# Transformer trunk with two attentions, a dense feed-forward and routed experts

A Trainium2 kernel in raw Bass, and a series of changes to it. Each change is traced through the code, then its result is given.

The kernel streams weight units through a ring of SBUF slots; for each unit the scalar engine writes a rounded high part into `w_hi`, and the vector and GpSimd engines write the remainder into `w_lo`. The tensor engine multiplies each pair of split operands with three matmuls (`mm3`), and `hi_made`, `lo_made_dve`, `lo_made_pool` and `used` order the three split slots between engines. Attention runs over 16 heads as a software pipeline whose stages trail each other by the `_LAG` constants, and `spread` transposes the results and splits them for the next projection. A router then picks two of eight experts per token, and the expert pass runs over gathered tokens, with a second pass guarded by `flag` for an expert that has more than 128 tokens. All engines run their own streams, and hand-written semaphore counts are the only ordering between them.

## The inputs

The reference program's inputs, by name, type and shape:

~~~text
x: float32 [1, 256, 1024]
a_norm: float32 [1, 1024]
a_w_in: float32 [1, 1024, 3656]
a_w_out: float32 [1, 1024, 1024]
kv_norm: float32 [1024]
w_kv: float32 [1024, 2064]
b_f: float32 [16]
b_norm: float32 [1, 1024]
b_w_q: float32 [1, 1024, 1024]
b_w_out: float32 [1, 1024, 1024]
ffn_norm: float32 [2, 1024]
dense_w_gate_up: float32 [1, 1024, 5632]
dense_w_down: float32 [1, 2816, 1024]
moe_router: float32 [1, 1024, 8]
moe_w_gate_up: float32 [1, 8, 1024, 5632]
moe_w_down: float32 [1, 8, 2816, 1024]
final_norm: float32 [1024]
~~~

## The kernel

This version passes the check below. Parts that the changes do not touch are left out, as marked.

~~~python
from contextlib import ExitStack
import numpy as np
import concourse.bass as bass
from concourse import mybir
F32 = mybir.dt.float32
F32R = mybir.dt.float32r
I32 = mybir.dt.int32
ALU = mybir.AluOpType
ACT = mybir.ActivationFunctionType
AX_X = mybir.AxisListType.X
P = 128
SEQ = 256
D = 1024
HEADS = 16
HD = 64
IDX_HEADS = 8
F = 2816
EXPERTS = 8
CHUNK = 64
TOPK = 64
EPS = 1e-6
T = SEQ // P
KC = D // P
FB = F // 256
HALF = 512
UNIT = 4 * HALF
A_TAIL = HD + IDX_HEADS
LOG = P + SEQ
BLOCKS = [
# ... lines 30 to 36 left out
WIDTH = {"tail_a": A_TAIL, "tail_f": HEADS, "router": EXPERTS}
B_A, B_OUT_A, B_Q, B_KV, B_OUT_B, B_ROUTER = range(0, 8), range(8, 10), range(10, 12), range(12, 17), range(17, 19), 19
B_FORGET = B_KV[2]
SPREAD_BEHIND = {B_OUT_A[-1]: 2, B_Q[-1]: 4, B_OUT_B[-1]: 6}
NORM_BEHIND = {B_OUT_A[-1]: 1, B_OUT_B[-1]: 3}
BEFORE_ATTENTION = (B_A[-1], B_KV[-1])
BEFORE_ROUTING = (B_OUT_B[-1], B_ROUTER)
SPREAD_A, SPREAD_B = 1, 5
FFN_UNITS = 3 * FB
def first_unit(b):
    before = sum(1 if BLOCKS[i][0] in WIDTH else 2 for i in range(b))
    return before + (FFN_UNITS if b >= B_Q[0] else 0)
DENSE_U = first_unit(9) + 2
PRE = first_unit(B_ROUTER) + 1
MOE_UNITS = EXPERTS * FFN_UNITS
RING_PRE = 6
RING = 11
SPLIT = 3
TURN_LAG, PV_LAG, OUT_LAG, SPREAD_LAG = 1, 2, 2, 4
STEPS = HEADS + SPREAD_LAG
AHEAD = 3
ROUTE_EXP, ROUTE_CHOSEN, ROUTE_STEPS = 5, 9, 17
ZEROED = 4
NEG = -1e30
TAKEN = -3e38
def unit_words(u):
    for b, (kind, _) in enumerate(BLOCKS):
        if kind in WIDTH and first_unit(b) == u:
            return KC * WIDTH[kind]
    return UNIT
def gate_up_unit(b, half):
    return 3 * b - (1 if b else 0) + half
def down_unit(b, blocks=FB):
    return 3 * b + (4 if b < blocks - 1 else 2)
# ... lines 71 to 74 left out
def dve_part(words):
    return (words * 21 // 32) // 8 * 8
# ... lines 77 to 83 left out
def trunk(nc, x, pre_stream, moe_stream, gain_cols, final_norm, b_f, consts, out):
    with ExitStack() as ctx:
        def sb(name, shape, dt=F32):
            return ctx.enter_context(nc.sbuf_tensor(name, shape, dt))
        def sem(name):
            return ctx.enter_context(nc.semaphore(name))
# ... lines 90 to 106 left out
        ps = ctx.enter_context(nc.psum_tensor("ps", [P, 8, HALF], F32))
# ... lines 108 to 187 left out
        def raw_slot(u):
            if u < PRE:
                return u % RING_PRE, u // RING_PRE + 1
            m = u - PRE
            s = m % RING
            return s, (sum(1 for v in range(PRE) if v % RING_PRE == s)) + m // RING + 1
# ... lines 194 to 197 left out
        SPREAD = [0, None, 1, 3, 2, None, 4]
# ... lines 199 to 208 left out
        TURNING = [b for b, (kind, _) in enumerate(BLOCKS) if kind.startswith(("rope", "copy", "tail_a"))]
        ROPING = [b for b, (kind, _) in enumerate(BLOCKS) if kind.startswith(("rope", "tail_a"))]
        TURNED = T * len(TURNING)
        def norm_of(b):
            return None if BLOCKS[b][0] == "res" else 0 if b in B_A else 2 if b < B_ROUTER else 3
        def rstd_of(b, t):
            return rstd[:, 2 * norm_of(b) + t:2 * norm_of(b) + t + 1]
        def spread_bank(s, j):
            return 2 + j % 2 if s in (SPREAD_A, SPREAD_B) else 6 + j % 2 if s == 4 else 4 + j % 2 if s == 2 else 4 + j
        def spread_round(n):
            first = 1 + SPREAD_LAG
            return (n - first) // 2 if n >= first and (n - first) % 2 == 0 else None
        def round_chunks(s):
            return 1 if s in (SPREAD_A, SPREAD_B) else 2
        def round_no(s, j):
            return sum(KC // round_chunks(i) for i in range(s)) + j + 1
        def chunks_of(s, j):
            return range(j * round_chunks(s), (j + 1) * round_chunks(s))
        def turn_no(b, t):
            return T * TURNING.index(b) + t + 1
        def rope_no(b, t):
            return T * ROPING.index(b) + t + 1
        def evict_of(b, t):
            return block_evict[T * b + t]
        def bank_of(b, t):
            return ((b + (b >= B_Q[0])) % 2) * 2 + t
        TAILS = [b for b, (kind, _) in enumerate(BLOCKS) if kind in WIDTH]
        def gate_bank(b, t):
            return (6 if b == 0 else 4) + t
        def block_ready(eng, b, t):
            if t == 0:
                eng.wait_ge(tile0_done, b + 1)
            else:
                eng.wait_ge(used, units_of(b)[-1] + 1)
        def moe_used(eng, it, m):
            eng.wait_ge(used, it * (2 * FFN_UNITS) + (PRE + m + 1))
        def units_of(b):
            n = 1 if BLOCKS[b][0] in WIDTH else 2
            return range(first_unit(b), first_unit(b) + n)
        block = ctx.enter_context(nc.Block())
        @block.sync
        def _(sp):
# ... lines 251 to 269 left out
            for m in range(RING):
# ... lines 271 to 274 left out
                load(PRE + m)
            def stream(first, last, back):
                with sp.Fori(first, last) as j:
                    for s in range(RING):
                        split_done(j * RING + (PRE - RING + s + 1))
                        sp.dma_start(raw_at(s, UNIT), moe_stream[j * RING + (s - back)]).then_inc(landed[s], 16)
            stream(1, MOE_UNITS // RING, 0)
            sp.wait_ge(route_step, ROUTE_STEPS)
            with sp.If(sp.value_load(flag[0:1, 0:1], min_val=0, max_val=1) > 0):
                stream(MOE_UNITS // RING, 2 * MOE_UNITS // RING, MOE_UNITS)
# ... lines 285 to 291 left out
        def _(act):
# ... lines 293 to 299 left out
            def norm(n):
                for t in range(T):
                    nc.scalar.activation(xhat[:, t, :], h[:, t, :], ACT.Square,
                                         accum_out=ssq[:, 2 * n + t:2 * n + t + 1]).then_inc(squares, 1)
                act.wait_ge(mean_made, n + 1)
                c = 2 * n
                nc.scalar.activation(std[:, c:c + 2], ms[:, c:c + 2], ACT.Sqrt).then_inc(std_made, 1)
            def spread(s, rounds=range(KC // 2)):
                for j in rounds:
                    act.wait_ge(spread_turned, round_no(s, j))
                    if s == 0 and j == 0:
                        act.wait_ge(small_landed, 32)
                    for c in chunks_of(s, j):
                        src = ps[:, spread_bank(s, j), (c % 2) * SEQ:(c % 2 + 1) * SEQ]
                        g = SPREAD[s]
                        scale = 1.0 if g is None else gains[:, g * KC + c:g * KC + c + 1]
                        nc.scalar.activation(x_hi[:, c, :], src, ACT.Copy, scale=scale).then_inc(spread_hi, 1)
            def turn_out(b):
                kind, c = BLOCKS[b]
                for t in range(T):
# ... lines 320 to 334 left out
                    else:
                        dst = qiT if kind == "rope_index" else qT
                        scale = HD ** -0.5 if kind.endswith("q") else 1.0
                        nc.scalar.activation(dst[:, 4 * c:4 * c + 4, tok], src, ACT.Copy, scale=scale).then_inc(turned_out, 1)
            def use(u):
                hi(u + AHEAD)
            def after_block(b):
                kind, c = BLOCKS[b]
                if kind in ("v", "copy_k", "copy_q"):
                    act.wait_ge(rstd_made, norm_of(b) + 1)
                if kind == "v":
                    for t in range(T):
                        block_ready(act, b, t)
                        nc.scalar.activation(val[:, t, c * HALF:(c + 1) * HALF], ps[:, bank_of(b, t), :], ACT.Copy,
                                             scale=rstd_of(b, t)).then_inc(evict_act, 1)
                if kind in ("copy_k", "copy_q"):
                    for t in range(T):
                        block_ready(act, b, t)
                        if t == 0 and b - 1 in TURNING:
                            act.wait_ge(block_turned, turn_no(b - 1, T - 1))
                        nc.scalar.activation(stage[:, t, :], ps[:, bank_of(b, t), :], ACT.Copy,
                                             scale=rstd_of(b, t)).then_inc(evict_act, 1)
            def blocks(bs):
                for b in bs:
                    s = SPREAD_BEHIND.get(b)
                    first, last = units_of(b)[0], units_of(b)[-1]
                    if b == B_FORGET + 2:
                        forget_rows()
                    if first != last:
                        use(first)
                    else:
                        n = TAILS.index(b) + 1
                        act.wait_ge(tail_product, n)
                        width = WIDTH[BLOCKS[b][0]]
                        nc.scalar.activation(tailT[0:width, :], ps[0:width, bank_of(b, 0), 0:SEQ], ACT.Copy).then_inc(tail_copied, 1)
                    if s:
                        spread(s, (0, 1))
                    if b == B_FORGET + 1:
                        forget()
                    if b - 1 in TURNING:
                        turn_out(b - 1)
                    after_block(b)
                    if s:
                        spread(s, (2, 3))
                    if b in NORM_BEHIND:
                        act.wait_ge(*evict_of(b, T - 1))
                        norm(NORM_BEHIND[b])
                    if b not in BEFORE_ATTENTION + BEFORE_ROUTING:
                        use(last)
                    if b == 3:
                        for i in range(IDX_HEADS):
                            act.wait_ge(index_done, i + 1)
                            if i >= 2:
                                act.wait_ge(score_step, 2 * (i - 1))
                            nc.scalar.activation(relu[:, i % 2, :], ps[:, 6 + i % 2, 0:LOG], ACT.Relu).then_inc(relu_done, 1)
            def forget():
                act.wait_ge(f_step, 2)
                nc.scalar.activation(fe[:, :], fa[:, :], ACT.Exp, scale=-1.0).then_inc(f_exp, 1)
                act.wait_ge(f_exp, 1)
                nc.scalar.activation(fl[:, :], fe[:, :], ACT.Ln, bias=1.0).then_inc(f_ln, 1)
            def forget_rows():
                act.wait_ge(f_out, 2)
                act.dma_start(kT[HD:HD + 1, 0, :, :], neg_fT[:, 0, :]).then_inc(f_landed, 16)
                act.dma_start(kT[0:1, 1, :, :], neg_fT[:, 1, :]).then_inc(f_landed, 16)
            def attention(k):
                for n in range(STEPS):
                    if n < HEADS:
# ... lines 402 to 405 left out
                        for t, cols in ((0, slice(0, P)), (1, slice(P, LOG))):
                            nc.scalar.activation(prob[:, n % 2, cols], logit[:, n % 2, cols], ACT.Exp,
                                                 bias=neg_max[:, 2 * n + t:2 * n + t + 1],
                                                 accum_out=row_sum[:, 2 * n + t:2 * n + t + 1]).then_inc(exp_done, 1)
                    m = n - TURN_LAG
                    if 0 <= m < HEADS:
                        g = k * HEADS + m
                        act.wait_ge(probs_turned, g + 1)
                        if m >= 2:
                            act.wait_ge(pv_done, g - 1)
                        nc.scalar.activation(probT[:, m % 2, :], ps[:, 4 + m % 2, 0:LOG], ACT.Copy).then_inc(probT_made, 1)
                    if n == HEADS:
                        use(units_of(BEFORE_ATTENTION[k])[-1])
                    if spread_round(n) is not None:
                        spread((SPREAD_A, SPREAD_B)[k], [spread_round(n)])
            spread(0)
            for u in range(AHEAD - 1):
                hi(u)
# ... lines 424 to 430 left out
            for b in range(FB + 1):
                if b < FB:
                    use(DENSE_U + gate_up_unit(b, 0))
                if b >= 1:
                    act.wait_ge(hid_turned, b)
# ... lines 436 to 451 left out
                if 1 <= b < FB - 1:
                    use(DENSE_U + down_unit(b - 1))
            use(DENSE_U + down_unit(FB - 2))
            spread(3)
            use(DENSE_U + down_unit(FB - 1))
            act.wait_ge(added, 4)
            norm(2)
            blocks(B_Q)
            blocks(B_KV)
            attention(1)
            blocks(B_OUT_B)
            blocks([B_ROUTER])
            act.wait_ge(route_step, ROUTE_EXP)
            for t in range(T):
                nc.scalar.activation(r_exp[:, t, :], r_in[:, t, 0:EXPERTS], ACT.Exp, bias=r_neg[:, t:t + 1]).then_inc(route_exp, 1)
            for b in BEFORE_ROUTING:
                use(units_of(b)[-1])
            def hi_moe(it, m):
                s = m % RING
                _, n = raw_slot(PRE + m)
                act.wait_ge(landed[s], it * (16 * 2 * FFN_UNITS // RING) + 16 * n)
                moe_used(act, it, m - SPLIT)
                nc.scalar.activation(w_hi[:, (PRE + m) % SPLIT, :], raw_at(s, UNIT), ACT.Copy).then_inc(hi_made, 1)
            def tokens_out(it, e, buf):
                for c in range(KC):
                    if c % 4 == 0:
                        act.wait_ge(gathered, it * 4 + (2 * e + c // 4 + 1))
                    nc.scalar.activation(x_hi[:, c, buf * P:(buf + 1) * P],
                                         ps[:, 6 + c // 4, (c % 4) * P:(c % 4 + 1) * P], ACT.Copy,
                                         scale=gains[:, 4 * KC + c:4 * KC + c + 1]).then_inc(token_hi, 1)
# ... lines 482 to 485 left out
            def hid_moe(it, n):
                act.wait_ge(hid_turned, it * (2 * FB) + (FB + n + 1))
                moe_used(act, it, 3 * (n - 2) + 4)
                nc.scalar.activation(hid_hi[:, n % 2, :, 0:P],
                                     ps[:, 4 + n % 2, 0:256].rearrange("p (c n) -> p c n", c=2),
                                     ACT.Copy).then_inc(hid_hi_made, 1)
# ... lines 492 to 512 left out
            def y_out_of_psum(it, e):
                moe_used(act, it, expert_unit(FB * e + FB - 1, "down"))
                nc.scalar.activation(y_out[:, 0:HALF], ps[:, 0, :], ACT.Copy).then_inc(evict_act, 1)
            def experts(second):
                e0, n0, m0 = EXPERTS * second, EXPERTS * FB * second, MOE_UNITS * second
                if second:
                    for m in range(m0, m0 + AHEAD):
                        hi_moe(0, m)
                tokens_out(0, e0, 0)
                hi_moe(0, m0 + AHEAD)
                silu_moe(0, n0)
                hi_moe(0, m0 + AHEAD + 1)
                hid_moe(0, n0)
                hi_moe(0, m0 + AHEAD + 2)
                silu_moe(0, n0 + 1)
                hi_moe(0, m0 + AHEAD + 3)
                hi_moe(0, m0 + AHEAD + 4)
                with act.Fori(0, EXPERTS // 2 - 1) as it:
                    for p in range(2):
                        expert(it, e0 + p, False)
                expert(0, e0 + EXPERTS - 2, False)
                expert(0, e0 + EXPERTS - 1, True)
# ... lines 535 to 540 left out
        def _(dve):
            def lo(u):
                words = words_of(u)
                s, _ = raw_slot(u)
                n = dve_part(words)
                dve.wait_ge(hi_made, u + 1)
                nc.vector.tensor_tensor(w_lo[:, u % SPLIT, 0:n], raw_at(s, n), w_hi[:, u % SPLIT, 0:n].bitcast(F32),
                                        ALU.subtract).then_inc(lo_made_dve, 1)
            def norm(n):
                c = 2 * n
                dve.wait_ge(squares, 2 * (n + 1))
                nc.vector.tensor_scalar(ms[:, c:c + 2], ssq[:, c:c + 2], 1.0 / D, EPS, ALU.mult, ALU.add).then_inc(mean_made, 1)
                dve.wait_ge(std_made, n + 1)
                nc.vector.reciprocal(rstd[:, c:c + 2], std[:, c:c + 2]).then_inc(rstd_made, 1)
                dve.wait_ge(rstd_made, n + 1)
                if n == 3:
                    for t in range(T):
                        nc.vector.tensor_scalar(xhat[:, t, :], h[:, t, :], rstd[:, c + t:c + t + 1], None,
                                                ALU.mult).then_inc(xhat_made, 1)
            def spread(s, rounds=range(KC // 2)):
                for j in rounds:
                    for c in chunks_of(s, j):
                        src = ps[:, spread_bank(s, j), (c % 2) * SEQ:(c % 2 + 1) * SEQ]
                        g = SPREAD[s]
                        dve.wait_ge(spread_hi, KC * s + round_chunks(s) * (j + 1))
                        hi_part = x_hi[:, c, :].bitcast(F32)
                        if g is None:
                            ins = nc.vector.tensor_tensor(x_lo[:, c, :], src, hi_part, ALU.subtract)
                        else:
                            ins = nc.vector.scalar_tensor_tensor(x_lo[:, c, :], src, gains[:, g * KC + c:g * KC + c + 1],
                                                                 hi_part, ALU.mult, ALU.subtract)
                        ins.then_inc(spread_lo, 1)
            f_steps = Count(f_step)
            def rope(b):
                kind, _ = BLOCKS[b]
                heads = 1 if kind == "tail_a" else 8
                for t in range(T):
                    block_ready(dve, b, t)
                    if t == 0 and b - 1 in TURNING:
                        dve.wait_ge(block_turned, turn_no(b - 1, T - 1))
                    src = ps[:, bank_of(b, t), 0:heads * HD].rearrange("p (h j d) -> p h j d", j=2, d=HD // 2)
# ... lines 582 to 595 left out
            def forget():
                b = B_FORGET
                for t in range(T):
                    block_ready(dve, b, t)
                    nc.vector.scalar_tensor_tensor(fz[:, t, :], ps[:, bank_of(b, t), 0:HEADS], rstd_of(b, t), bf_rows[:, :],
                                                   ALU.mult, ALU.add).then_inc(evict_dve, 1)
                dve.wait_ge(evict_dve, evict_of(b, T - 1)[1])
                zf = fz.rearrange("p t n -> p (t n)")
                f_steps.by(nc.vector.scalar_tensor_tensor(fa[:, :], zf, -1.0, zf, ALU.mult, ALU.max))
                f_steps.by(nc.vector.tensor_scalar(f_tok.rearrange("p t n -> p (t n)"), zf, 0.0, None, ALU.min))
            def forget_sum():
                dve.wait_ge(f_ln, 1)
                dve.wait_ge(f_step, 2)
                f_steps.by(nc.vector.tensor_tensor(lf[:, :], f_tok.rearrange("p t n -> p (t n)"), fl[:, :], ALU.subtract))
            def forget_out():
                dve.wait_ge(f_cum, 1)
                nc.vector.tensor_copy(f_tok.rearrange("p t n -> p (t n)"), ps[:, 6, 0:2 * HEADS]).then_inc(f_out, 1)
                nc.vector.tensor_scalar(neg_fT, ps[0:HEADS // 2, 7, :].rearrange("c (o t) -> c o t", o=2), -1.0, None, ALU.mult).then_inc(f_out, 1)
            def after_block(b):
                kind, c = BLOCKS[b]
                if b in ROPING:
                    rope(b)
                elif kind == "res":
                    for t in range(T):
                        block_ready(dve, b, t)
                        cols = h[:, t, c * HALF:(c + 1) * HALF]
                        nc.vector.tensor_tensor(cols, ps[:, bank_of(b, t), :], cols, ALU.add).then_inc(evict_dve, 1)
                elif kind == "tail_f":
                    forget()
                elif kind == "router":
                    for t in range(T):
                        block_ready(dve, b, t)
                        nc.vector.tensor_scalar(r_in[:, t, 0:EXPERTS], ps[:, bank_of(b, t), 0:EXPERTS], rstd_of(b, t), None,
                                                ALU.mult).then_inc(evict_dve, 1)
            scores = Count(score_step)
            spans = ((slice(0, P), slice(0, P)), (slice(P, LOG), slice(2 * P, LOG)))
            def add_scores():
                for i in range(IDX_HEADS):
                    dve.wait_ge(relu_done, i + 1)
                    if i:
                        dve.wait_ge(score_step, scores.n)
                    for t, (cols, _) in enumerate(spans):
                        if i == 0:
                            scores.by(nc.vector.tensor_scalar(score[:, cols], relu[:, 0, cols], wi[:, t, 0:1], None, ALU.mult))
                        else:
                            scores.by(nc.vector.scalar_tensor_tensor(score[:, cols], relu[:, i % 2, cols], wi[:, t, i:i + 1],
                                                                     score[:, cols], ALU.mult, ALU.add))
                dve.wait_ge(score_step, scores.n)
                for t, (_, own) in enumerate(spans):
                    scores.by(nc.vector.tensor_tensor(score[:, own], score[:, own], chunk_mask, ALU.add))
                dve.wait_ge(score_step, scores.n)
            def choose_keys():
                for t, (cols, _) in enumerate(spans):
                    scores.by(nc.vector.max(top8[:, t, :], score[:, cols]))
                dve.wait_ge(score_step, scores.n)
                for t, (cols, _) in enumerate(spans):
                    scores.by(nc.vector.match_replace(score[:, cols], top8[:, t, :], score[:, cols], TAKEN))
                dve.wait_ge(score_step, scores.n)
            rounds = [0]
            def blocks(bs):
                for b in bs:
                    s = SPREAD_BEHIND.get(b)
                    first, last = units_of(b)[0], units_of(b)[-1]
                    if b == B_FORGET + 2:
                        forget_out()
                    if first != last:
                        lo(first + AHEAD)
                    if s:
                        spread(s, (0, 1))
                    if b == B_FORGET + 1:
                        forget_sum()
                    if b == 3:
                        add_scores()
                    for _ in range({4: 2, 5: 2, 6: 4}.get(b, 0)):
                        choose_keys()
                        rounds[0] += 1
                    if b == 6:
                        assert rounds[0] * 8 == TOPK
                        nc.vector.tensor_scalar(masks[:, :], score[:, :], TAKEN / 2, NEG, ALU.is_gt, ALU.mult).then_inc(mask_made, 1)
                    after_block(b)
                    if s:
                        spread(s, (2, 3))
                    if b in NORM_BEHIND:
                        norm(NORM_BEHIND[b])
                    if b not in BEFORE_ATTENTION + BEFORE_ROUTING:
                        lo(last + AHEAD)
            def attention(k):
                for n in range(STEPS):
                    if n < HEADS:
                        g = k * HEADS + n
                        dve.wait_ge(logits_done, g + 1)
                        if n >= 2:
                            dve.wait_ge(exp_done, 2 * (g - 1))
                        for t, cols in ((0, slice(0, P)), (1, slice(P, LOG))):
                            src, dst = ps[:, n % 2, cols], logit[:, n % 2, cols]
                            add = (masks if k == 0 else causal)[:, cols]
                            steps.by(nc.vector.tensor_tensor_reduce(dst, src, add, 1.0, TAKEN, ALU.add, ALU.max,
                                                                    row_max[:, 2 * n + t:2 * n + t + 1]))
                        dve.wait_ge(max_step, steps.n)
                        two = slice(2 * n, 2 * n + 2)
                        if k == 0:
                            nc.vector.tensor_scalar(neg_max[:, two], row_max[:, two], -1.0, None, ALU.mult).then_inc(masked, 1)
                        else:
                            steps.by(nc.vector.tensor_tensor(full_max[:, two], row_max[:, two], f_tok[:, :, n], ALU.add))
                            dve.wait_ge(max_step, steps.n)
                            nc.vector.tensor_tensor(neg_max[:, two], f_tok[:, :, n], full_max[:, two], ALU.subtract).then_inc(masked, 1)
                    m = n - OUT_LAG
                    if 0 <= m < HEADS:
                        g = k * HEADS + m
                        two = slice(2 * m, 2 * m + 2)
                        dve.wait_ge(exp_done, 2 * (g + 1))
                        nc.vector.reciprocal(row_inv[:, two], row_sum[:, two]).then_inc(inv_made, 1)
                        dve.wait_ge(inv_made, g + 1)
                        dve.wait_ge(pv_done, g + 1)
                        for t in range(T):
                            nc.vector.tensor_scalar(xhat[:, t, m * HD:(m + 1) * HD], ps[:, 6 + m % 2, t * HD:(t + 1) * HD],
                                                    row_inv[:, 2 * m + t:2 * m + t + 1], None, ALU.mult).then_inc(head_out, 1)
                    if n == HEADS + 2:
                        lo(units_of(BEFORE_ATTENTION[k])[-1] + AHEAD)
                    if spread_round(n) is not None:
                        spread((SPREAD_A, SPREAD_B)[k], [spread_round(n)])
            steps = Count(max_step)
            dve.wait_ge(small_landed, 32)
            spread(0)
            for u in range(AHEAD - 1):
                lo(u)
            norm(0)
            lo(AHEAD - 1)
            dve.wait_ge(consts_landed, 16)
            blocks(B_A)
# ... lines 726 to 763 left out
            route = Count(route_step)
            def link(ins):
                route.by(ins)
                dve.wait_ge(route_step, route.n)
            nc.vector.memset(r_in[:, :, EXPERTS:14], TAKEN).then_inc(route_step, 1)
            nc.vector.memset(r_rep[:, :, :], TAKEN).then_inc(route_step, 1)
# ... lines 770 to 773 left out
            for t in range(T):
                route.by(nc.vector.max(r_top[:, t, :], r_in[:, t, :]))
            dve.wait_ge(route_step, route.n)
            link(nc.vector.tensor_scalar(r_neg, r_top[:, :, 0], -1.0, None, ALU.mult))
            assert route.n == ROUTE_EXP
            link(nc.vector.tensor_copy(r_rep[:, :, 0:2], r_top[:, :, 0:2]))
            for t in range(T):
                route.by(nc.vector.match_replace(r_out[:, t, :], r_rep[:, t, :], r_in[:, t, :], -TAKEN))
            dve.wait_ge(route_step, route.n)
            link(nc.vector.tensor_scalar(chosen, r_out[:, :, 0:EXPERTS], -TAKEN / 2, None, ALU.is_gt))
            assert route.n == ROUTE_CHOSEN
            dve.wait_ge(route_exp, 2)
            link(nc.vector.tensor_tensor(gate, r_exp, chosen, ALU.mult))
            link(nc.vector.tensor_reduce(r_den, gate, AX_X, ALU.add))
            link(nc.vector.reciprocal(r_inv, r_den))
            for t in range(T):
                route.by(nc.vector.tensor_scalar(gate[:, t, :], gate[:, t, :], r_inv[:, t:t + 1], None, ALU.mult))
            dve.wait_ge(route_step, route.n)
            dve.wait_ge(route_cum, 1)
            link(nc.vector.tensor_copy(slot, ps[:, 6, 0:16].rearrange("p (t n) -> p t n", t=T)))
            def lo_moe(it, m):
                s = m % RING
                n = dve_part(UNIT)
                i = (PRE + m) % SPLIT
                dve.wait_ge(hi_made, it * 66 + (PRE + m + 1))
                nc.vector.tensor_tensor(w_lo[:, i, 0:n], raw_at(s, n), w_hi[:, i, 0:n].bitcast(F32),
                                        ALU.subtract).then_inc(lo_made_dve, 1)
# ... lines 801 to 805 left out
            def pick_tokens(it, e):
                dve.wait_ge(gathered, it * 4 + 2 * e)
                for t in range(T):
                    ins = nc.vector.tensor_scalar(pick[:, t, :], iota1, column(slot, t, it, e), column(chosen, t, it, e),
                                                  ALU.is_equal, ALU.mult)
                    ins.then_inc(pick_made, 1)
# ... lines 812 to 817 left out
            def tokens_out(it, e, buf):
                for c in range(KC):
                    dve.wait_ge(token_hi, it * (2 * KC) + (KC * e + 4 * (c // 4 + 1)))
                    nc.vector.scalar_tensor_tensor(x_lo[:, c, buf * P:(buf + 1) * P],
                                                   ps[:, 6 + c // 4, (c % 4) * P:(c % 4 + 1) * P],
                                                   gains[:, 4 * KC + c:4 * KC + c + 1],
                                                   x_hi[:, c, buf * P:(buf + 1) * P].bitcast(F32),
                                                   ALU.mult, ALU.subtract).then_inc(token_lo, 1)
            def hid_moe(it, n):
                dve.wait_ge(silu_done, it * (2 * FB) + (T * FB + n + 1))
                dve.wait_ge(hid_turned, it * (2 * FB) + (FB + n - 1))
                nc.vector.tensor_tensor(hid[:, n % 2, :], ps[:, 2 + n % 2, 256:512], silu[:, n % 2, :], ALU.mult).then_inc(hid_done, 1)
# ... lines 830 to 862 left out
            def add_experts(it, e):
                for q in range(4):
                    t, c = q // 2, q % 2
                    dve.wait_ge(scattered, it * 8 + (4 * e + q + 1))
                    cols = h[:, t, c * HALF:(c + 1) * HALF]
                    nc.vector.tensor_tensor(cols, ps[:, 6 + q % 2, :], cols, ALU.add).then_inc(added, 1)
            def overflow_flag():
                dve.wait_ge(route_cum, 2)
                link(nc.vector.tensor_reduce(r_most, ps[:, 3, 0:8], AX_X, ALU.max))
                link(nc.vector.tensor_scalar(flag[:, :], r_most, float(P), None, ALU.is_gt))
                assert route.n == ROUTE_STEPS
            def experts(second):
                e0, n0, m0 = EXPERTS * second, EXPERTS * FB * second, MOE_UNITS * second
                if second:
                    dve.wait_ge(gate_picked, 2 * EXPERTS)
                    dve.wait_ge(pick_made, 2 * EXPERTS)
                    nc.vector.tensor_scalar(slot, slot, -float(P), None, ALU.add).then_inc(shifted, 1)
                    dve.wait_ge(shifted, 1)
                    for m in range(m0, m0 + AHEAD):
                        lo_moe(0, m)
                pick_tokens(0, e0)
                if not second:
                    overflow_flag()
                    for b in BEFORE_ROUTING:
                        lo(units_of(b)[-1] + AHEAD)
                tokens_out(0, e0, 0)
                lo_moe(0, m0 + AHEAD)
                hid_moe(0, n0)
                lo_moe(0, m0 + AHEAD + 1)
                hid_lo_moe(0, n0)
                lo_moe(0, m0 + AHEAD + 2)
                hid_moe(0, n0 + 1)
                lo_moe(0, m0 + AHEAD + 3)
                lo_moe(0, m0 + AHEAD + 4)
                with dve.Fori(0, EXPERTS // 2 - 1) as it:
                    for p in range(2):
                        expert(it, e0 + p, False)
                expert(0, e0 + EXPERTS - 2, False)
                expert(0, e0 + EXPERTS - 1, True)
            experts(0)
            with dve.If(dve.value_load(flag[0:1, 0:1], min_val=0, max_val=1) > 0):
                experts(1)
            nc.vector.tensor_copy(top8[:, 0, 0:1], row_sum[:, 0:1]).then_inc(h_final, 1)
# ... lines 906 to 911 left out
        def _(pool):
            def lo_part(i, s, words):
                n = dve_part(words)
                nc.gpsimd.tensor_tensor(w_lo[:, i, n:words], raw[:, s * UNIT + n:s * UNIT + words],
                                        w_hi[:, i, n:words].bitcast(F32), ALU.subtract).then_inc(lo_made_pool, 1)
            def lo(u):
                pool.wait_ge(hi_made, u + 1)
                lo_part(u % SPLIT, raw_slot(u)[0], words_of(u))
# ... lines 920 to 936 left out
            for b in range(len(BLOCKS)):
# ... lines 938 to 948 left out
                if b in ROPING:
                    rope(b)
            def stream(first, last):
                with pool.Fori(first, last) as j:
                    for m in range(FFN_UNITS):
# ... lines 954 to 966 left out
        def _(pe):
            def mm3(dst, xh, xl, wh, wl, first, last):
                pe.matmul(dst, xh, wh, start=first, stop=False)
                pe.matmul(dst, xh, wl, start=False, stop=False)
                return pe.matmul(dst, xl, wh, start=False, stop=last)
            def split_of(u):
                pe.wait_ge(lo_made_dve, u + 1)
                pe.wait_ge(lo_made_pool, u + 1)
                return w_hi[:, u % SPLIT, :], w_lo[:, u % SPLIT, :]
            def spread(s, rounds=range(KC // 2)):
                src = xhat if s in (SPREAD_A, SPREAD_B) else h
                for j in rounds:
                    if s == 0 and j == 0:
                        pe.wait_ge(x_landed, 16)
                    elif s in (SPREAD_A, SPREAD_B):
                        pe.wait_ge(head_out, 2 * (HEADS * (s == SPREAD_B) + 2 * (j + 1)))
                    elif s in (2, 6):
                        pe.wait_ge(*evict_of((B_OUT_A if s == 2 else B_OUT_B)[j // 2], T - 1))
                    elif s == 3:
                        pe.wait_ge(added, T * (j // 2 + 1))
                    if j >= 2 and spread_bank(s, j) == spread_bank(s, j - 2):
                        pe.wait_ge(spread_lo, KC * s + round_chunks(s) * (j - 1))
                    for c in chunks_of(s, j):
                        for t in range(T):
                            at_col = (c % 2) * SEQ + t * P
                            mm = pe.transpose(ps[:, spread_bank(s, j), at_col:at_col + P], src[:, t, c * P:(c + 1) * P], ident)
                    mm.then_inc(spread_turned, 1)
            def project_tail(b, s=None):
                width = WIDTH[BLOCKS[b][0]]
                wh, wl = split_of(units_of(b)[0])
                if s is not None:
                    pe.wait_ge(spread_lo, KC * (s + 1))
                for c in range(KC):
                    cols = slice(c * width, (c + 1) * width)
# ... lines 1001 to 1004 left out
                for t in range(T):
                    pe.transpose(ps[:, bank_of(b, t), 0:width], tailT[0:width, t * P:(t + 1) * P],
                                 ident[0:width, 0:width]).then_inc((tile0_done, used)[t], 1)
            def project(b, s=None):
                if b in TAILS:
                    return project_tail(b, s)
                us = units_of(b)
                chunks = KC // len(us)
                for i, u in enumerate(us):
                    wh, wl = split_of(u)
                    if s is not None:
                        pe.wait_ge(spread_lo, KC * s + (i + 1) * chunks)
                    for t in range(T):
                        for k in range(chunks):
# ... lines 1019 to 1053 left out
            def index():
                pe.wait_ge(turned_out, turn_no(1, T - 1))
                pe.wait_ge(zeroed, ZEROED)
                for i in range(IDX_HEADS):
                    if i >= 2:
                        pe.wait_ge(relu_done, i - 1)
                    c, bank, key = i // 2, 6 + i % 2, (kiT_low, kiT_high)[i % 2]
                    pe.matmul(ps[:, bank, 0:P], qiT[:, c, 0:P], key[:, 0:P], start=True, stop=True)
                    pe.matmul(ps[:, bank, P:LOG], qiT[:, c, P:SEQ], key, start=True, stop=True).then_inc(index_done, 1)
            def attention(k):
                for n in range(STEPS):
# ... lines 1065 to 1084 left out
                    if 0 <= m < HEADS:
# ... lines 1086 to 1089 left out
                        if m >= 2:
                            pe.wait_ge(head_out, 2 * (g - 1))
                        cols = slice(m * HD, (m + 1) * HD)
                        bank = 6 + m % 2
                        pe.matmul(ps[:, bank, 0:HD], probT[:, m % 2, 0:P], val[:, 0, cols], start=True, stop=True)
                        pe.matmul(ps[:, bank, HD:2 * HD], probT[:, m % 2, P:2 * P], val[:, 0, cols], start=True, stop=False)
                        pe.matmul(ps[:, bank, HD:2 * HD], probT[:, m % 2, 2 * P:LOG], val[:, 1, cols],
                                  start=False, stop=True).then_inc(pv_done, 1)
                    if spread_round(n) is not None:
                        spread((SPREAD_A, SPREAD_B)[k], [spread_round(n)])
            def forget():
                pe.wait_ge(consts_landed, 16)
                pe.wait_ge(f_step, 3)
                l0, l1 = lf[:, 0:HEADS], lf[:, HEADS:2 * HEADS]
                pe.matmul(ps[:, 6, 0:HEADS], upper, l0, start=True, stop=True)
                pe.matmul(ps[:, 6, HEADS:2 * HEADS], ones, l0, start=True, stop=False)
                pe.matmul(ps[:, 6, HEADS:2 * HEADS], upper, l1, start=False, stop=True)
                pairs = HEADS // 2
                for o in range(2):
                    even_or_odd = slice(o, HEADS, 2)
                    tile0, tile1 = slice(o * SEQ, o * SEQ + P), slice(o * SEQ + P, (o + 1) * SEQ)
                    pe.matmul(ps[0:pairs, 7, tile0], l0[:, even_or_odd], upper, start=True, stop=True)
                    pe.matmul(ps[0:pairs, 7, tile1], l0[:, even_or_odd], ones, start=True, stop=False)
                    mm = pe.matmul(ps[0:pairs, 7, tile1], l1[:, even_or_odd], upper, start=False, stop=True)
                mm.then_inc(f_cum, 1)
# ... lines 1115 to 1130 left out
            for b in range(FB + 1):
                for i in range(2):
                    if b < FB:
                        wh, wl = split_of(DENSE_U + gate_up_unit(b, i))
                        if b == 0:
                            pe.wait_ge(spread_lo, KC * 2 + 4 * (i + 1))
                        for t in range(T):
                            if b >= 2 and i == 0:
# ... lines 1139 to 1172 left out
            attention(1)
            blocks(B_OUT_B, SPREAD_B)
            blocks([B_ROUTER], 6)
            pe.wait_ge(route_step, ROUTE_CHOSEN)
            pe.matmul(ps[:, 6, 0:8], upper, chosen[:, 0, :], start=True, stop=True)
            pe.matmul(ps[:, 6, 8:16], ones, chosen[:, 0, :], start=True, stop=False)
            pe.matmul(ps[:, 6, 8:16], upper, chosen[:, 1, :], start=False, stop=True).then_inc(route_cum, 1)
            pe.matmul(ps[:, 3, 0:8], ones, chosen[:, 0, :], start=True, stop=False)
            pe.matmul(ps[:, 3, 0:8], ones, chosen[:, 1, :], start=False, stop=True).then_inc(route_cum, 1)
            pe.wait_ge(xhat_made, T)
            def split_of_moe(it, m):
                pe.wait_ge(lo_made_dve, it * (2 * FFN_UNITS) + (PRE + m + 1))
                pe.wait_ge(lo_made_pool, it * (2 * FFN_UNITS) + (PRE + m + 1))
                i = (PRE + m) % SPLIT
                return w_hi[:, i, :], w_lo[:, i, :]
# ... lines 1188 to 1235 left out
            def scatter(it, e, last):
# ... lines 1237 to 1240 left out
                for q in range(4):
# ... lines 1242 to 1244 left out
                    pe.matmul(ps[:, 6 + q % 2, :], gateT[:, t * P:(t + 1) * P], y_out[:, c * HALF:(c + 1) * HALF],
                              start=True, stop=True).then_inc(scattered, 1)
            def expert(it, e, last):
                for b in range(2, FB if last else FB + 2):
# ... lines 1249 to 1261 left out
                if last:
                    turn_hid(it, FB * e + FB - 1)
                    down(it, FB * e + FB - 1)
                    scatter(it, e, last)
            def experts(second):
                e0, n0 = EXPERTS * second, EXPERTS * FB * second
                gather(0, e0)
                pe.wait_ge(token_lo, KC * e0 + KC // 2)
                gate_up(0, n0, 0)
                pe.wait_ge(token_lo, KC * (e0 + 1))
                gate_up(0, n0, 1)
                gate_up(0, n0 + 1, 0)
                turn_hid(0, n0)
                gate_up(0, n0 + 1, 1)
                down(0, n0)
                with pe.Fori(0, EXPERTS // 2 - 1) as it:
                    for p in range(2):
                        expert(it, e0 + p, False)
                expert(0, e0 + EXPERTS - 2, False)
                expert(0, e0 + EXPERTS - 1, True)
# ... lines 1282 to 1298 left out
def kernel(x, a_norm, a_w_in, a_w_out, kv_norm, w_kv, b_f, b_norm, b_w_q, b_w_out, ffn_norm, dense_w_gate_up,
# ... lines 1300 to 1305 left out
    def tail_unit(w):
# ... lines 1307 to 1309 left out
        return [unit]
    def ffn_units(gate_up, down, to, first, blocks):
        gu = gate_up.reshape(2, 4, P, 2, FB, 256).transpose(4, 0, 2, 1, 3, 5).reshape(FB, 2, P, UNIT)
        dn = down.reshape(FB, 2, P, D).transpose(0, 2, 1, 3).reshape(FB, P, UNIT)
# ... lines 1314 to 1349 left out
    aps = {n: nc.dram_tensor(n, a.shape, F32, kind="ExternalInput").ap() for n, a in arrays.items()}
    out = nc.dram_tensor("out", (1, SEQ, D), F32, kind="ExternalOutput").ap()
# ... lines 1352 to 1354 left out
~~~

## The check

Each version is built for the chip and then run in the instruction-level simulator with its race detector on. The run must end, and the outputs must be finite and agree with the reference within bounds. A version can fail by a data race (a PSUM bank conflict among them), a semaphore race, a deadlock, NaN or inf, wrong values, a read of memory that it has not written, or a refusal by the build. The simulator fills memory that was never written with NaN and refuses most reads of bytes that still belong to an earlier tile.

## Change 1, to the kernel above

~~~diff
--- before.py
+++ after.py
@@ -52,7 +52,7 @@
 RING_PRE = 6
 RING = 11
 SPLIT = 3
-TURN_LAG, PV_LAG, OUT_LAG, SPREAD_LAG = 1, 2, 2, 4
+TURN_LAG, PV_LAG, OUT_LAG, SPREAD_LAG = 2, 3, 4, 5
 STEPS = HEADS + SPREAD_LAG
 AHEAD = 3
 ROUTE_EXP, ROUTE_CHOSEN, ROUTE_STEPS = 5, 9, 17
@@ -216,14 +216,8 @@
         def spread_bank(s, j):
             return 2 + j % 2 if s in (SPREAD_A, SPREAD_B) else 6 + j % 2 if s == 4 else 4 + j % 2 if s == 2 else 4 + j
         def spread_round(n):
-            first = 1 + SPREAD_LAG
-            return (n - first) // 2 if n >= first and (n - first) % 2 == 0 else None
-        def round_chunks(s):
-            return 1 if s in (SPREAD_A, SPREAD_B) else 2
-        def round_no(s, j):
-            return sum(KC // round_chunks(i) for i in range(s)) + j + 1
-        def chunks_of(s, j):
-            return range(j * round_chunks(s), (j + 1) * round_chunks(s))
+            first = 3 + SPREAD_LAG
+            return (n - first) // 4 if n >= first and (n - first) % 4 == 0 else None
         def turn_no(b, t):
             return T * TURNING.index(b) + t + 1
         def rope_no(b, t):
@@ -306,10 +300,10 @@
                 nc.scalar.activation(std[:, c:c + 2], ms[:, c:c + 2], ACT.Sqrt).then_inc(std_made, 1)
             def spread(s, rounds=range(KC // 2)):
                 for j in rounds:
-                    act.wait_ge(spread_turned, round_no(s, j))
+                    act.wait_ge(spread_turned, 4 * s + j + 1)
                     if s == 0 and j == 0:
                         act.wait_ge(small_landed, 32)
-                    for c in chunks_of(s, j):
+                    for c in (2 * j, 2 * j + 1):
                         src = ps[:, spread_bank(s, j), (c % 2) * SEQ:(c % 2 + 1) * SEQ]
                         g = SPREAD[s]
                         scale = 1.0 if g is None else gains[:, g * KC + c:g * KC + c + 1]
@@ -559,10 +553,10 @@
                                                 ALU.mult).then_inc(xhat_made, 1)
             def spread(s, rounds=range(KC // 2)):
                 for j in rounds:
-                    for c in chunks_of(s, j):
+                    for c in (2 * j, 2 * j + 1):
                         src = ps[:, spread_bank(s, j), (c % 2) * SEQ:(c % 2 + 1) * SEQ]
                         g = SPREAD[s]
-                        dve.wait_ge(spread_hi, KC * s + round_chunks(s) * (j + 1))
+                        dve.wait_ge(spread_hi, KC * s + 2 * (j + 1))
                         hi_part = x_hi[:, c, :].bitcast(F32)
                         if g is None:
                             ins = nc.vector.tensor_tensor(x_lo[:, c, :], src, hi_part, ALU.subtract)
@@ -710,7 +704,7 @@
                         for t in range(T):
                             nc.vector.tensor_scalar(xhat[:, t, m * HD:(m + 1) * HD], ps[:, 6 + m % 2, t * HD:(t + 1) * HD],
                                                     row_inv[:, 2 * m + t:2 * m + t + 1], None, ALU.mult).then_inc(head_out, 1)
-                    if n == HEADS + 2:
+                    if n == PV_LAG:
                         lo(units_of(BEFORE_ATTENTION[k])[-1] + AHEAD)
                     if spread_round(n) is not None:
                         spread((SPREAD_A, SPREAD_B)[k], [spread_round(n)])
@@ -979,14 +973,14 @@
                     if s == 0 and j == 0:
                         pe.wait_ge(x_landed, 16)
                     elif s in (SPREAD_A, SPREAD_B):
-                        pe.wait_ge(head_out, 2 * (HEADS * (s == SPREAD_B) + 2 * (j + 1)))
+                        pe.wait_ge(head_out, 2 * (HEADS * (s == SPREAD_B) + 4 * (j + 1)))
                     elif s in (2, 6):
                         pe.wait_ge(*evict_of((B_OUT_A if s == 2 else B_OUT_B)[j // 2], T - 1))
                     elif s == 3:
                         pe.wait_ge(added, T * (j // 2 + 1))
                     if j >= 2 and spread_bank(s, j) == spread_bank(s, j - 2):
-                        pe.wait_ge(spread_lo, KC * s + round_chunks(s) * (j - 1))
-                    for c in chunks_of(s, j):
+                        pe.wait_ge(spread_lo, KC * s + 2 * (j - 1))
+                    for c in (2 * j, 2 * j + 1):
                         for t in range(T):
                             at_col = (c % 2) * SEQ + t * P
                             mm = pe.transpose(ps[:, spread_bank(s, j), at_col:at_col + P], src[:, t, c * P:(c + 1) * P], ident)
~~~

This change lengthens the attention lags, spreads the attention output in four two-chunk rounds, and moves the vector engine's deferred `lo` from `n == HEADS + 2` to `n == PV_LAG`. Two things are to be checked: whether `hi_made` can reach the count this `lo` awaits at that step, and whether each `spread` round's `head_out` wait covers every head its chunks read.

Block 7, `B_A[-1]`, ends in unit 14, so the moved call is `lo(17)` and its `dve.wait_ge(hi_made, u + 1)` asks for 18. `blocks` skips `use(last)` for this block, and the scalar engine issues `use(14)`, hence `hi(17)`, under `if n == HEADS:`, its step 16. The vector engine now asks at step 3, where `hi_made` is 17. By then it has raised `masked` to 4, and with `OUT_LAG` 4 it has made no `head_out`.

The scalar engine's Exp of head 4 reads `neg_max[:, 8:10]`, written by the instruction that raises `masked` to 5, which stands behind the blocked `lo`. A second chain closes too: the tensor engine's value matmuls of head 2 await `head_out` 2, so `pv_done` stays at 2, while `probT` of head 4 awaits 3. Step 16 is out of reach, so 18 never comes.

Each `spread` round reads 256 columns, heads 4j to 4j+3. Two increments per head make `4 * (j + 1)` heads the right count, but the vector engine never reaches those heads. The engines wait in a circle.

Verdict: it deadlocks.

Result: the version deadlocked.

~~~text
DeadlockException: Deadlock detected!
simulate(): machine quiescent with 11 timeline(s) still parked — deadlock:
  Core 0: DVE waits for ACT, ACT waits for DVE.
  The program has branches, so an instruction said to be still to come may never run.
  Core 0: DVE is stuck at I-3505 (TensorTensor, kernel.py:541): hi_made (Sem116) is 17 and must be >= 18. ACT I-803 (Activation, kernel.py:293) would add 1, but comes 67 instructions after I-709, where ACT is stuck; 316 more instructions would add to it.
  Core 0: ACT is stuck at I-709 (EventSemaphore, just before kernel.py:401): masked (Sem143) is 4 and must be >= 5. DVE I-3511 (TensorScalarPtr, kernel.py:691) would add 1, but comes 6 instructions after I-3505, where DVE is stuck; 27 more instructions would add to it.
[cut]
~~~

## Change 2, to the kernel above

This one passes the check and is taken as given; later changes start from it.

~~~diff
--- before.py
+++ after.py
@@ -52,7 +52,7 @@
 RING_PRE = 6
 RING = 11
 SPLIT = 3
-TURN_LAG, PV_LAG, OUT_LAG, SPREAD_LAG = 1, 2, 2, 4
+TURN_LAG, PV_LAG, OUT_LAG, SPREAD_LAG = 2, 3, 4, 5
 STEPS = HEADS + SPREAD_LAG
 AHEAD = 3
 ROUTE_EXP, ROUTE_CHOSEN, ROUTE_STEPS = 5, 9, 17
@@ -216,14 +216,8 @@
         def spread_bank(s, j):
             return 2 + j % 2 if s in (SPREAD_A, SPREAD_B) else 6 + j % 2 if s == 4 else 4 + j % 2 if s == 2 else 4 + j
         def spread_round(n):
-            first = 1 + SPREAD_LAG
-            return (n - first) // 2 if n >= first and (n - first) % 2 == 0 else None
-        def round_chunks(s):
-            return 1 if s in (SPREAD_A, SPREAD_B) else 2
-        def round_no(s, j):
-            return sum(KC // round_chunks(i) for i in range(s)) + j + 1
-        def chunks_of(s, j):
-            return range(j * round_chunks(s), (j + 1) * round_chunks(s))
+            first = 3 + SPREAD_LAG
+            return (n - first) // 4 if n >= first and (n - first) % 4 == 0 else None
         def turn_no(b, t):
             return T * TURNING.index(b) + t + 1
         def rope_no(b, t):
@@ -306,10 +300,10 @@
                 nc.scalar.activation(std[:, c:c + 2], ms[:, c:c + 2], ACT.Sqrt).then_inc(std_made, 1)
             def spread(s, rounds=range(KC // 2)):
                 for j in rounds:
-                    act.wait_ge(spread_turned, round_no(s, j))
+                    act.wait_ge(spread_turned, 4 * s + j + 1)
                     if s == 0 and j == 0:
                         act.wait_ge(small_landed, 32)
-                    for c in chunks_of(s, j):
+                    for c in (2 * j, 2 * j + 1):
                         src = ps[:, spread_bank(s, j), (c % 2) * SEQ:(c % 2 + 1) * SEQ]
                         g = SPREAD[s]
                         scale = 1.0 if g is None else gains[:, g * KC + c:g * KC + c + 1]
@@ -559,10 +553,10 @@
                                                 ALU.mult).then_inc(xhat_made, 1)
             def spread(s, rounds=range(KC // 2)):
                 for j in rounds:
-                    for c in chunks_of(s, j):
+                    for c in (2 * j, 2 * j + 1):
                         src = ps[:, spread_bank(s, j), (c % 2) * SEQ:(c % 2 + 1) * SEQ]
                         g = SPREAD[s]
-                        dve.wait_ge(spread_hi, KC * s + round_chunks(s) * (j + 1))
+                        dve.wait_ge(spread_hi, KC * s + 2 * (j + 1))
                         hi_part = x_hi[:, c, :].bitcast(F32)
                         if g is None:
                             ins = nc.vector.tensor_tensor(x_lo[:, c, :], src, hi_part, ALU.subtract)
@@ -979,14 +973,14 @@
                     if s == 0 and j == 0:
                         pe.wait_ge(x_landed, 16)
                     elif s in (SPREAD_A, SPREAD_B):
-                        pe.wait_ge(head_out, 2 * (HEADS * (s == SPREAD_B) + 2 * (j + 1)))
+                        pe.wait_ge(head_out, 2 * (HEADS * (s == SPREAD_B) + 4 * (j + 1)))
                     elif s in (2, 6):
                         pe.wait_ge(*evict_of((B_OUT_A if s == 2 else B_OUT_B)[j // 2], T - 1))
                     elif s == 3:
                         pe.wait_ge(added, T * (j // 2 + 1))
                     if j >= 2 and spread_bank(s, j) == spread_bank(s, j - 2):
-                        pe.wait_ge(spread_lo, KC * s + round_chunks(s) * (j - 1))
-                    for c in chunks_of(s, j):
+                        pe.wait_ge(spread_lo, KC * s + 2 * (j - 1))
+                    for c in (2 * j, 2 * j + 1):
                         for t in range(T):
                             at_col = (c % 2) * SEQ + t * P
                             mm = pe.transpose(ps[:, spread_bank(s, j), at_col:at_col + P], src[:, t, c * P:(c + 1) * P], ident)
~~~

## Change 3, on top of change 2

~~~diff
--- before.py
+++ after.py
@@ -352,8 +352,6 @@
                 for b in bs:
                     s = SPREAD_BEHIND.get(b)
                     first, last = units_of(b)[0], units_of(b)[-1]
-                    if b == B_FORGET + 2:
-                        forget_rows()
                     if first != last:
                         use(first)
                     else:
@@ -365,6 +363,8 @@
                         spread(s, (0, 1))
                     if b == B_FORGET + 1:
                         forget()
+                    if b == B_FORGET + 2:
+                        forget_rows()
                     if b - 1 in TURNING:
                         turn_out(b - 1)
                     after_block(b)
@@ -373,7 +373,7 @@
                     if b in NORM_BEHIND:
                         act.wait_ge(*evict_of(b, T - 1))
                         norm(NORM_BEHIND[b])
-                    if b not in BEFORE_ATTENTION + BEFORE_ROUTING:
+                    if b not in BEFORE_ATTENTION:
                         use(last)
                     if b == 3:
                         for i in range(IDX_HEADS):
@@ -408,7 +408,7 @@
                         if m >= 2:
                             act.wait_ge(pv_done, g - 1)
                         nc.scalar.activation(probT[:, m % 2, :], ps[:, 4 + m % 2, 0:LOG], ACT.Copy).then_inc(probT_made, 1)
-                    if n == HEADS:
+                    if n == PV_LAG:
                         use(units_of(BEFORE_ATTENTION[k])[-1])
                     if spread_round(n) is not None:
                         spread((SPREAD_A, SPREAD_B)[k], [spread_round(n)])
@@ -458,8 +458,6 @@
             act.wait_ge(route_step, ROUTE_EXP)
             for t in range(T):
                 nc.scalar.activation(r_exp[:, t, :], r_in[:, t, 0:EXPERTS], ACT.Exp, bias=r_neg[:, t:t + 1]).then_inc(route_exp, 1)
-            for b in BEFORE_ROUTING:
-                use(units_of(b)[-1])
             def hi_moe(it, m):
                 s = m % RING
                 _, n = raw_slot(PRE + m)
@@ -650,14 +648,14 @@
                 for b in bs:
                     s = SPREAD_BEHIND.get(b)
                     first, last = units_of(b)[0], units_of(b)[-1]
-                    if b == B_FORGET + 2:
-                        forget_out()
                     if first != last:
                         lo(first + AHEAD)
                     if s:
                         spread(s, (0, 1))
                     if b == B_FORGET + 1:
                         forget_sum()
+                    if b == B_FORGET + 2:
+                        forget_out()
                     if b == 3:
                         add_scores()
                     for _ in range({4: 2, 5: 2, 6: 4}.get(b, 0)):
@@ -671,7 +669,7 @@
                         spread(s, (2, 3))
                     if b in NORM_BEHIND:
                         norm(NORM_BEHIND[b])
-                    if b not in BEFORE_ATTENTION + BEFORE_ROUTING:
+                    if b not in BEFORE_ATTENTION:
                         lo(last + AHEAD)
             def attention(k):
                 for n in range(STEPS):
@@ -704,7 +702,7 @@
                         for t in range(T):
                             nc.vector.tensor_scalar(xhat[:, t, m * HD:(m + 1) * HD], ps[:, 6 + m % 2, t * HD:(t + 1) * HD],
                                                     row_inv[:, 2 * m + t:2 * m + t + 1], None, ALU.mult).then_inc(head_out, 1)
-                    if n == HEADS + 2:
+                    if n == PV_LAG:
                         lo(units_of(BEFORE_ATTENTION[k])[-1] + AHEAD)
                     if spread_round(n) is not None:
                         spread((SPREAD_A, SPREAD_B)[k], [spread_round(n)])
@@ -785,6 +783,9 @@
             dve.wait_ge(route_step, route.n)
             dve.wait_ge(route_cum, 1)
             link(nc.vector.tensor_copy(slot, ps[:, 6, 0:16].rearrange("p (t n) -> p t n", t=T)))
+            link(nc.vector.tensor_reduce(r_most, ps[:, 6, 16:24], AX_X, ALU.max))
+            link(nc.vector.tensor_scalar(flag[:, :], r_most, float(P), None, ALU.is_gt))
+            assert route.n == ROUTE_STEPS
             def lo_moe(it, m):
                 s = m % RING
                 n = dve_part(UNIT)
@@ -860,11 +861,6 @@
                     dve.wait_ge(scattered, it * 8 + (4 * e + q + 1))
                     cols = h[:, t, c * HALF:(c + 1) * HALF]
                     nc.vector.tensor_tensor(cols, ps[:, 6 + q % 2, :], cols, ALU.add).then_inc(added, 1)
-            def overflow_flag():
-                dve.wait_ge(route_cum, 2)
-                link(nc.vector.tensor_reduce(r_most, ps[:, 3, 0:8], AX_X, ALU.max))
-                link(nc.vector.tensor_scalar(flag[:, :], r_most, float(P), None, ALU.is_gt))
-                assert route.n == ROUTE_STEPS
             def experts(second):
                 e0, n0, m0 = EXPERTS * second, EXPERTS * FB * second, MOE_UNITS * second
                 if second:
@@ -875,10 +871,6 @@
                     for m in range(m0, m0 + AHEAD):
                         lo_moe(0, m)
                 pick_tokens(0, e0)
-                if not second:
-                    overflow_flag()
-                    for b in BEFORE_ROUTING:
-                        lo(units_of(b)[-1] + AHEAD)
                 tokens_out(0, e0, 0)
                 lo_moe(0, m0 + AHEAD)
                 hid_moe(0, n0)
@@ -1170,9 +1162,9 @@
             pe.wait_ge(route_step, ROUTE_CHOSEN)
             pe.matmul(ps[:, 6, 0:8], upper, chosen[:, 0, :], start=True, stop=True)
             pe.matmul(ps[:, 6, 8:16], ones, chosen[:, 0, :], start=True, stop=False)
-            pe.matmul(ps[:, 6, 8:16], upper, chosen[:, 1, :], start=False, stop=True).then_inc(route_cum, 1)
-            pe.matmul(ps[:, 3, 0:8], ones, chosen[:, 0, :], start=True, stop=False)
-            pe.matmul(ps[:, 3, 0:8], ones, chosen[:, 1, :], start=False, stop=True).then_inc(route_cum, 1)
+            pe.matmul(ps[:, 6, 8:16], upper, chosen[:, 1, :], start=False, stop=True)
+            pe.matmul(ps[:, 6, 16:24], ones, chosen[:, 0, :], start=True, stop=False)
+            pe.matmul(ps[:, 6, 16:24], ones, chosen[:, 1, :], start=False, stop=True).then_inc(route_cum, 1)
             pe.wait_ge(xhat_made, T)
             def split_of_moe(it, m):
                 pe.wait_ge(lo_made_dve, it * (2 * FFN_UNITS) + (PRE + m + 1))
~~~

This change issues the deferred splits earlier, moves `forget_rows` and `forget_out` later within their block, and computes `flag` from bank 6 right after `slot`. Two things are to be checked: whether scalar and vector engines split every unit once, in one order, without a cyclic wait on `hi_made`, and whether the single `route_cum` increment covers every column read into `slot` and `r_most`.

`blocks` skips the last unit only for `BEFORE_ATTENTION` on both engines. With `PRE` 70, `use(68)` and `use(69)` make `hi(71)` and `hi(72)`, matched by `lo(71)` and `lo(72)`; both old loops are gone and `hi_moe` and `lo_moe` start at unit 73. Each unit is split once, in ascending order. At step 3 of the first attention the vector engine raises `masked` to 4 before `lo(17)` awaits `hi_made` 18; the scalar engine's step 3 needs `neg_max` of head 3 and `probs_turned` 2, nothing behind that `lo`. In block 16 the scalar engine runs `use(first)` before `forget_rows` awaits `f_out`, and the vector engine runs `lo` before `forget_out`, so neither waits backwards.

Five matmuls fill columns 0:8, 8:16 and 16:24 of bank 6, and the last carries `route_cum`. The TensorE page of the Trainium skill says matmuls complete in program order, so count 1 covers all 24 columns. Each group closes before the next `start=True`, which the PSUM page says clears bits and not data. `slot`, `r_most` and `flag` bring `route_step` to 15, 16 and 17.

Verdict: it passes the check.

Result: the version passed the check.

## Change 4, on top of change 2

~~~diff
--- before.py
+++ after.py
@@ -408,7 +408,7 @@
                         if m >= 2:
                             act.wait_ge(pv_done, g - 1)
                         nc.scalar.activation(probT[:, m % 2, :], ps[:, 4 + m % 2, 0:LOG], ACT.Copy).then_inc(probT_made, 1)
-                    if n == HEADS:
+                    if n == PV_LAG:
                         use(units_of(BEFORE_ATTENTION[k])[-1])
                     if spread_round(n) is not None:
                         spread((SPREAD_A, SPREAD_B)[k], [spread_round(n)])
@@ -458,8 +458,6 @@
             act.wait_ge(route_step, ROUTE_EXP)
             for t in range(T):
                 nc.scalar.activation(r_exp[:, t, :], r_in[:, t, 0:EXPERTS], ACT.Exp, bias=r_neg[:, t:t + 1]).then_inc(route_exp, 1)
-            for b in BEFORE_ROUTING:
-                use(units_of(b)[-1])
             def hi_moe(it, m):
                 s = m % RING
                 _, n = raw_slot(PRE + m)
~~~

This change moves the scalar engine's deferred `use` in `attention` from `n == HEADS` to `n == PV_LAG` and deletes its `use` loop over `BEFORE_ROUTING`. Two things are to be checked: whether the `w_hi` slot written at the earlier step is free by then, and whether every unit whose `lo` waits on `hi_made` still has a matching `hi`.

At step 3 the scalar engine calls `use(14)`, hence `hi(17)`, in `w_hi` slot 17 % 3 = 2, last held by unit 14. Unit 14 is the last of block 7, projected before the attention, and `block_ready` releases that block's second tile only at `used` 15. The slot has been consumed, and the vector engine's `lo(17)` at step 18 finds its count earlier than before. This place holds.

`blocks` still skips `use(last)` for `BEFORE_ATTENTION + BEFORE_ROUTING`. With `PRE` 70, the deleted loop was what called `use(68)` and `use(69)`, so `hi(71)` and `hi(72)` never issue and `hi_made` stands at 71 after unit 70. In `experts` the vector engine runs `pick_tokens`, `overflow_flag`, then `lo(71)`, which awaits `hi_made` 72. Its `tokens_out`, the source of `token_lo`, stands behind. The tensor engine awaits `token_lo` 4 before `gate_up(0, n0, 0)`, so unit 70 is not used and `used` stays at 70. The scalar engine's next split, `hi_moe(0, 3)`, awaits `used` 71 through `moe_used(act, it, m - SPLIT)`. Increment 72 waits on itself: a deadlock.

Verdict: it deadlocks.

Result: the version deadlocked.

~~~text
DeadlockException: Deadlock detected!
simulate(): machine quiescent with 19 timeline(s) still parked — deadlock:
  core 0 I-1334: parked on SemWait { wait: SyncWait { sync_type: semaphore, id: 119, ant_name: Some("used"), wait_mode: sem_ge_imm, wait_value: Some(71), wait_reg: None }, receive_overhead_ns: 8 }
  core 0 I-1336: parked on DeviceAcquire { device: Engine { engine: Activation, component: WAIT_STAGE }, role: OTHER, parts: DeviceParts { mask: 65535, mode: 0 } }
  core 0 I-298: parked on SemWait { wait: SyncWait { sync_type: semaphore, id: 117, ant_name: Some("lo_made_dve"), wait_mode: sem_ge_reg, wait_value: None, wait_reg: Some("SP_tmp_295") }, receive_overhead_ns: 0 }
[cut]
~~~
